# A change to a kernel

A Trainium2 kernel in raw Bass. Each change is traced through the code before it is run; then its result is given, and at the end why.

## The inputs

From the reference program:

~~~python
D_MODEL = 1024
BATCH = 1
SEQ = 128
DEPTH = 2
DEC_BATCH = 1
DEC_SEQ = 512
PAST_LEN = 128
GRID_W = 64
CHUNK = 64
N_DIR = 2
N_EVEN = (DEPTH + 1) // 2
N_ODD = DEPTH // 2
ALPHA = (2.0 * DEPTH) ** 0.25
BETA = (8.0 * DEPTH) ** -0.25
H_A = 4
DK_A = 128
DV_A = 128
H_B = 4
DK_B = 128
DV_B = 128
W_A = H_A * DV_A
W_B = H_B * DV_B
EVEN_SIZES = (H_A * DK_A, H_A * DK_A, W_A, W_A, N_DIR * H_A, N_DIR * H_A, H_B * DK_B, H_B * DK_B, W_B, W_B)
EVEN_SPLITS = [int(s) for s in np.cumsum(EVEN_SIZES)[:-1]]
EVEN_IN = int(sum(EVEN_SIZES))
D_INNER = 2 * D_MODEL
P_C = 64
H_C = D_INNER // P_C
G_C = 4
J_C = H_C // G_C
N_C = 128
D_CONV = 5
CONV_DIM = D_INNER + 2 * G_C * N_C
ODD_IN = D_INNER + CONV_DIM + N_DIR * H_C
N_KEYS = 128
N_EXPERTS = N_KEYS * N_KEYS
H_P = 8
D_QK = 256
D_HALF = D_QK // 2
TOPK = 16
PEER_BLOCK = 128
kernel_name = 'bidir_mlstm_retnet_ssd_peer_prefix_trunk'
~~~

The reference program's inputs, by name, type and shape:

~~~text
x_prompt: float32 [1, 128, 1024]
x_sample: float32 [1, 512, 1024]
c: float32 [1, 1024]
c_ctx: float32 [1024]
state_mlstm_C: float32 [1, 1, 2, 4, 128, 128]
state_mlstm_n: float32 [1, 1, 2, 4, 128]
state_mlstm_m: float32 [1, 1, 2, 4]
state_ret: float32 [1, 1, 2, 4, 128, 128]
state_ssd: float32 [1, 1, 2, 32, 64, 128]
w_mod: float32 [2, 1024, 6144]
b_mod: float32 [2, 6144]
ln1_g: float32 [2, 1024]
ln1_b: float32 [2, 1024]
ln2_g: float32 [2, 1024]
ln2_b: float32 [2, 1024]
even_w_in: float32 [1, 1024, 4112]
mlstm_i_bias: float32 [1, 2, 4]
mlstm_f_bias: float32 [1, 2, 4]
ret_log_decay: float32 [1, 2, 4]
even_gn_a: float32 [1, 4, 128]
even_gn_b: float32 [1, 4, 128]
even_w_out: float32 [1, 1024, 1024]
odd_w_in: float32 [1, 1024, 5184]
odd_conv_w: float32 [1, 5, 3072]
odd_conv_b: float32 [1, 3072]
odd_dt_bias: float32 [1, 2, 32]
odd_a_log: float32 [1, 2, 32]
odd_d: float32 [1, 32]
odd_norm_w: float32 [1, 2048]
odd_w_out: float32 [1, 2048, 1024]
peer_w_q: float32 [2, 1024, 2048]
peer_sub_keys: float32 [2, 8, 2, 128, 128]
peer_u: float32 [2, 16384, 1024]
peer_v: float32 [2, 16384, 1024]
~~~

## The kernel

This version passes the check below. Parts that the changes do not touch are left out, as marked.

~~~python
import numpy as np
import concourse.bass as bass
from concourse import mybir
from contextlib import ExitStack
D = 1024
P = 128
SEQ, DEC = 128, 512
T = SEQ + DEC
NT = T // P
KD = D // P
DEPTH = 2
GRID_W = 64
# ... lines 13 to 15 left out
DH = 128
W_A = NH * DH
D_INNER = 2 * D
P_C, N_C, G_C, J_C = 64, 128, 4, 8
H_C = G_C * J_C
D_CONV = 5
CONV_DIM = D_INNER + 2 * G_C * N_C
GC = J_C * P_C
# ... lines 24 to 26 left out
SLICE = 256
NSLOT = 8
# ... lines 29 to 44 left out
class Chain:
    def __init__(self, eng, sem):
        self.eng, self.sem, self.n = eng, sem, 0
    def do(self, ins):
        ins.then_inc(self.sem, 1)
        self.n = self.n + 1
    def settle(self):
        self.eng.wait_ge(self.sem, self.n)
    def link(self, ins):
        self.do(ins)
        self.settle()
def trunk(nc, a, o, upto):
# ... lines 57 to 62 left out
    AX = mybir.AxisListType.X
    stages = ["mod", "even", "peer0", "odd", "peer1"]
    run = stages[: stages.index(upto) + 1] if upto else stages
    ctx = ExitStack()
    def sb(name, shape, dt=f32, scope=None):
        return (scope or ctx).enter_context(nc.sbuf_tensor(name, shape, dt))
    def sem(name):
        return ctx.enter_context(nc.semaphore(name))
    x = sb("x", [P, NT, D])
    wsc = ExitStack()
    wideR = sb("wideR", [P, 2 * NT * D], f32r, scope=wsc)
    wsc.close()
# ... lines 75 to 77 left out
    ident = sb("ident", [P, P])
# ... lines 79 to 86 left out
    PS = ctx.enter_context(nc.psum_tensor("PS", [P, 8, 512], f32))
# ... lines 88 to 94 left out
    rx = ExitStack()
    ringR = sb("ringR", [P, NSLOT * KD * SLICE], f32r, scope=rx)
    oL = sb("oL", [P, KD, T], f32r, scope=rx)
    rx.close()
    W = KD * SLICE
# ... lines 100 to 105 stand in the diff
    base = ExitStack()
    mrow = sb("mrow", [2, NMOD], scope=base)
    bmod = wide[0:2, 4 * D:4 * D + NMOD]
    base.close()
    ev = ExitStack()
# ... lines 111 to 138 left out
    ev.close()
# ... lines 140 to 143 left out
    ln = ExitStack()
    rowsB = sb("rowsB", [P, 4, D], scope=ln)
    ln.close()
    od = ExitStack()
    xs = sb("xs", [P, NT, GC], scope=od)
# ... lines 149 to 154 stand in the diff
    cacc = sb("cacc", [P, 2, T + 2], scope=od)
    sx = EP[:].rearrange("p a j t -> p a (j t)")[:, :, 0:T]
    dtc = sb("dtc", [P, NT, 2, H_C], scope=od)
    av = sb("av", [P, NT, 2, H_C], scope=od)
    nac = sb("nac", [P, NT, 2, H_C], scope=od)
    wup = sb("wup", [P, NT, 2, H_C], scope=od)
    win = sb("win", [P, NT, 2, H_C], scope=od)
    dcy = sb("dcy", [P, NT, 2, H_C], scope=od)
    tri = sb("tri", [P, 2, P], scope=od)
    maskB = sb("maskB", [P, 2, P], bf16, scope=od)
# ... lines 165 to 172 stand in the diff
    zt = sb("zt", [P, 2, SLICE], scope=oz)
    nw = sb("nw", [P, 2 * KD], scope=oz)
    ssq = sb("ssq", [P, NT], scope=oz)
    rowsO = sb("rowsO", [P, 4, D], scope=oz)
    oz.close()
    y = wide[:, :].rearrange("p (n d) -> p n d", n=NT)
    mx.close()
    pu = ExitStack()
# ... lines 181 to 190 left out
    pu.close()
    KB = 256
    us = ExitStack()
# ... lines 194 to 201 left out
    us.close()
    cs = ExitStack()
# ... lines 204 to 210 left out
    cs.close()
    hs_ = ExitStack()
# ... lines 213 to 216 left out
    hs_.close()
# ... lines 218 to 240 left out
    pv.close()
# ... lines 242 to 248 left out
    products = sem("products")
    slot_full = [sem(f"slot_full{i}") for i in range(NSLOT)]
# ... lines 251 to 268 left out
    odd_loaded, dt_abs, dt_sp, a_ready, ac_ready, seg_exp = (sem(n) for n in
        ("odd_loaded", "dt_abs", "dt_sp", "a_ready", "ac_ready", "seg_exp"))
    pad_filled, conv_done, act_done, tr_evac, oexp_ready, op_ready, skip_ready, y_intra = (sem(n) for n in
        ("pad_filled", "conv_done", "act_done", "tr_evac", "oexp_ready", "op_ready", "skip_ready", "y_intra"))
    inter_done, xw_ready, upd_done, hst_loaded, hst_stored, z_silu, z_used, ssq_done, yt_v, yt_a, oo_evac = (sem(n) for n in
        ("inter_done", "xw_ready", "upd_done", "hst_loaded", "hst_stored", "z_silu", "z_used", "ssq_done", "yt_v", "yt_a", "oo_evac"))
# ... lines 275 to 277 left out
        ("act_gelu", "a_stored", "hot_ready", "g_evac", "g_stored", "w_ready", "acc_done", "iota_ready"))
    a_stored, g_stored = [a_stored, sem("a_stored1")], [g_stored, sem("g_stored1")]
    ev_consts, od_consts, dm_ready, decay_exp, alog_exp, nw_loaded, rr_ready = (sem(n) for n in
# ... lines 281 to 286 stand in the diff
        ("lo_u", "lo_v", "idx_ready", "v_evac"))
    gat_full = [sem(f"gat_full{i}") for i in range(NGAT)]
    a0_full = [sem(f"a0_full{i}") for i in range(8)]
# ... lines 290 to 292 left out
    at = {}
    slices = []
    uses = [0] * NSLOT
# ... lines 296 to 300 left out
    def tile_of(step, d):
        return step if d == 0 or step == 0 else NT - step
    def first_on(step, d):
        t = tile_of(step, d)
# ... lines 305 to 307 left out
    def earlier(u):
        s, h, d = UNITS[u]
        return [j for j in range(u) if UNITS[j][1] == h and tile_of(UNITS[j][0], UNITS[j][2]) == tile_of(s, d)][-1]
    def bc(v, n):
        return v.unsqueeze(len(v.shape)).broadcast_to(list(v.shape) + [n])
# ... lines 313 to 326 left out
    with ctx, nc.Block() as block:
        @block.tensor
        def _(pe):
            state = {"n": 0, "slice": 0}
            def done(ins, label):
                ins.then_inc(products, 1)
                state["n"] = state["n"] + 1
                at[label] = state["n"]
# ... lines 335 to 557 left out
            def peer(l):
# ... lines 559 to 611 left out
                for b in range(N_KEYS):
                    if b == B0:
                        for t in range(1, NT):
# ... lines 615 to 620 left out
                            done(nc.tensor.transpose(gP[:, 0, (t - 1) * P:t * P], hkt[:, t, 2, :], ident[:]), ("hk", l, t))
# ... lines 622 to 634 left out
                for m in range(NV_T - 2):
# ... lines 636 to 640 left out
                    done(last, ("vm", l, m))
# ... lines 642 to 646 left out
                for t in range(NT - 1):
                    if t >= 2:
                        values(NV_T - 2, t)
                    done(values(NV_T - 1, t), ("vt", l, t))
                at["vm", l, NV_T - 1] = at["v_end", l] = state["n"]
            def odd():
# ... lines 653 to 660 left out
                done(last, ("dt",))
                release_split(0, ("dt",))
                pe.wait_ge(a_ready, 1)
                for t in range(NT):
                    for d in range(2):
                        c = (t * 2 + d) * H_C
# ... lines 667 to 672 stand in the diff
                    q, j = g * 6 + m, 1 + g * 3 + m // 2
                    if m % 2 == 0:
                        ws[0] = take_split(j, a["w_xbc"][g, m // 2])
                    wh, wl = ws[0]
# ... lines 677 to 685 left out
                    done(last, ("xbc", g, m))
                    if m % 2 == 1:
                        release_split(j, ("xbc", g, m))
                def gate_branch(s, t):
# ... lines 690 to 698 left out
                    done(last, ("z", s, t))
                    if t == NT - 1:
                        release_split(13 + s, ("z", s, NT - 1))
                for g in range(G_C):
                    for m in range(7):
                        if m < 6 and (g == 0 or m > 0):
                            features(g, m)
                        mm = m - 1
                        if 0 <= mm < 5:
                            qq = g * 6 + mm
                            src = sx[:, mm % 2, :] if mm < 4 else BC[:, 0, :]
# ... lines 710 to 715 stand in the diff
                            for t in range(NT):
                                b = 4 + 2 * (n % 2) + (t == NT - 1)
                                last = nc.tensor.transpose(PS[:, b, (t % 4) * P:(t % 4 + 1) * P], src[:, t * P:(t + 1) * P], ident[:])
                            done(last, ("xt", g, mm))
# ... lines 720 to 722 left out
                    def between(s, d):
                        t = tile_of(s, d)
                        n, nu = (g * 4 + s - 1) * 2 + d, (g * 4 + s) * 2 + d
                        if s > 0:
                            if n >= 1:
                                pe.wait_ge(inter_done, n)
                            if s > 1:
                                pe.wait_ge(upd_done, nu - 1)
                            done(nc.tensor.matmul(PS[:, 2, :], BC[:, 1, t * P:(t + 1) * P], hst[:, d, :], start=True, stop=True),
                                 ("inter", g, s, d))
                        if s < NT - 1:
# ... lines 734 to 752 stand in the diff
                                         start=True, stop=True).then_inc(products, 1)
# ... lines 754 to 768 stand in the diff
                                features(g + 1, 0)
                            else:
# ... lines 771 to 783 stand in the diff
                    pe.wait_ge(inter_done, (g + 1) * 8)
                    pe.wait_ge(upd_done, (g + 1) * 8)
                for s in range(D_INNER // SLICE):
                    for t in range(NT):
                        if s or t >= 2:
                            gate_branch(s, t)
                pe.wait_ge(y_intra, G_C * NT)
                pe.wait_ge(z_used, D_INNER // SLICE * NT)
                for k in range(2 * KD):
# ... lines 793 to 796 left out
                    for t in range(NT):
                        dst = PS[:, b, 0:P] if t == 0 else PS[:, b + 1, (t - 1) * P:t * P]
                        last = nc.tensor.transpose(dst, y[:, t, k * P:(k + 1) * P], ident[:])
                    done(last, ("yt", k))
                pe.wait_ge(yt_v, 2 * KD)
                pe.wait_ge(yt_a, 2 * KD)
                for t in range(NT):
# ... lines 804 to 812 left out
                    done(last, ("oo", t))
# ... lines 814 to 824 left out
        def _(ve):
            V = nc.vector
            ch = Chain(ve, vec_chain)
            do, link, settle = ch.do, ch.link, ch.settle
# ... lines 829 to 871 left out
            def layer_norm(n, rows, gated):
# ... lines 873 to 875 left out
                for i in range(NT + 1):
                    if i < NT:
                        part, evac, count = gated(i)
                        V.scalar_tensor_tensor(halves(x[:, i, :]), halves(x[:, i, :]), ALPHA, part, ALU.mult, ALU.add).then_inc(evac, 1)
# ... lines 880 to 888 left out
                    if t >= 0:
                        ve.wait_ge(ln_normed, n * NT + t + 1)
                        ins = V.tensor_tensor(x[:, t, :], x[:, t, :], rows[0], ALU.mult)
                        if t < NT - 1:
                            ins.then_inc(x_scaled, 1)
                        else:
                            link(ins)
                            ve.wait_ge(x_tile, (n + 1) * (NT - 1))
                            V.tensor_tensor(x[:, t, :], x[:, t, :], rows[1], ALU.add).then_inc(x_ready, 1)
                ve.wait_ge(x_ready, n + 2)
            def even():
# ... lines 900 to 951 left out
                for fam in range(2):
# ... lines 953 to 999 left out
                    for i in range(NU + 3):
# ... lines 1001 to 1027 left out
                        num, inter = PS[:, 2 + u % 2, 0:width], PS[:, 2 + u % 2, 256:256 + width]
# ... lines 1029 to 1071 left out
                    hv = lambda t, h: f[:, t, fam * W_A + h * DH:fam * W_A + (h + 1) * DH]
# ... lines 1073 to 1094 left out
                def gated(t):
                    ve.wait_ge(products, at["eo", t])
                    part = PS[:, 2 * (t % 4):2 * (t % 4) + 2, :]
# ... lines 1098 to 1100 left out
            def peer(l):
# ... lines 1102 to 1187 left out
                def hots(q, half):
# ... lines 1189 to 1196 left out
                    else:
                        settle()
                        link(V.tensor_tensor(hots_[q % 3][:, 1], one, bc(gP[:, 0, ts], N_KEYS), ALU.mult))
                        V.tensor_tensor(hots_[q % 3][:, 2], one, bc(gP[:, 1, ts], N_KEYS), ALU.mult).then_inc(hot_ready, 1)
# ... lines 1201 to 1259 left out
                def gated(t):
# ... lines 1261 to 1264 left out
                    part = PS[:, 2 * t - 2:2 * t, :]
                    link(V.tensor_tensor(part, part, rowsP[3].rearrange("p (c d) -> p c d", c=2), ALU.mult))
                    return part, v_evac, l * 4 + t
                layer_norm(2 * l + 1, rowsP, gated)
            def odd():
                weight_low(0)
                weight_low(1)
                modulated(2)
# ... lines 1273 to 1278 stand in the diff
                                     brow[:, 0, :].unsqueeze(1).broadcast_to([P, NT, 64]), ALU.add))
                V.scalar_tensor_tensor(fl(av), fl(dtc), -1.0, fl(dtc), ALU.mult, ALU.max).then_inc(dt_abs, 1)
                ve.wait_ge(dt_sp, 1)
# ... lines 1282 to 1287 stand in the diff
                do(V.tensor_copy(fl(win), ac))
# ... lines 1289 to 1297 stand in the diff
                        if m < 6:
                            q = g * 6 + m
                            ve.wait_ge(pad_filled, q + 1)
                            if q >= 2:
                                ve.wait_ge(act_done, q - 1)
                            acc = cacc[:, q % 2, :]
                            w0 = g * 6 + m
                            link(V.tensor_scalar(acc, cpad[:, q % 2, 0:T + 2], cw[:, w0, 0:1], None, ALU.mult))
                            for j in range(1, D_CONV):
                                ins = V.scalar_tensor_tensor(acc, cpad[:, q % 2, j:j + T + 2], cw[:, w0, j:j + 1], acc, ALU.mult, ALU.add)
# ... lines 1308 to 1310 left out
                        mm = m - 1
                        if 0 <= mm < 5:
                            n = g * 5 + mm
                            ve.wait_ge(products, at["xt", g, mm])
                            dst = xs[:, :, mm * P:(mm + 1) * P] if mm < 4 else Btok[:, :, :]
# ... lines 1316 to 1320 left out
                    def between(s, d):
                        t = tile_of(s, d)
                        n, nu = (g * 4 + s - 1) * 2 + d, (g * 4 + s) * 2 + d
                        yt = y[:, t, g * GC:(g + 1) * GC]
                        if s > 0:
# ... lines 1326 to 1334 stand in the diff
                                if g >= 1:
# ... lines 1336 to 1343 stand in the diff
                    for t in range(NT):
# ... lines 1345 to 1358 stand in the diff
                        if (g * 4 + t) * 2 > 0 and t > 0:
                            ve.wait_ge(inter_done, (g * 4 + t) * 2)
                        V.tensor_tensor(yt, yt, PS[:, 7, :], ALU.add).then_inc(y_intra, 1)
                    ve.wait_ge(y_intra, g * NT + NT)
                    ve.wait_ge(inter_done, 8 * (g + 1))
                    ve.wait_ge(upd_done, 8 * (g + 1))
                for s in range(D_INNER // SLICE):
                    for t in range(NT):
                        n = s * NT + t
                        ve.wait_ge(z_silu, n + 1)
                        yt = y[:, t, s * SLICE:(s + 1) * SLICE]
                        V.tensor_tensor(yt, yt, zt[:, n % 2, :], ALU.mult).then_inc(z_used, 1)
# ... lines 1371 to 1373 left out
                for k in range(2 * KD):
                    ve.wait_ge(products, at["yt", k])
# ... lines 1376 to 1379 left out
                def gated(t):
                    ve.wait_ge(products, at["oo", t])
                    part = PS[:, 2 * (t % 4):2 * (t % 4) + 2, :]
                    link(V.scalar_tensor_tensor(part, part, ssq[:, t:t + 1], rowsO[:, 2 + (t > 0), :].rearrange("p (c d) -> p c d", c=2),
                                                ALU.mult, ALU.mult))
                    return part, oo_evac, t + 1
# ... lines 1386 to 1395 left out
        def _(act):
            S = nc.scalar
            ch = Chain(act, act_chain)
            do, link, settle = ch.do, ch.link, ch.settle
# ... lines 1400 to 1412 left out
            def tile_high(t):
# ... lines 1414 to 1416 left out
                S.activation(oH[:, :, tt], hT[:, :, tt], ACT.Copy).then_inc(hs_hi, 1)
            def weight_high(j):
# ... lines 1419 to 1422 left out
                S.activation(oHi[j % 2][:, 0:w], ring[:, j % 3, 0:w], ACT.Copy).then_inc(hi_w, 1)
# ... lines 1424 to 1444 left out
            def layer_norm(n):
                for t in range(NT):
                    act.wait_ge(ln_stats, n * NT + t + 1)
                    S.activation(rstd[:, t:t + 1], mv[:, t, 1:2], ACT.Sqrt, bias=eps[:, 0:1]).then_inc(dev_ready, 1)
                    act.wait_ge(ln_factors, n * NT + t + 1)
                    S.activation(x[:, t, :], x[:, t, :], ACT.Identity, bias=nmr[:, t:t + 1], scale=rstd[:, t:t + 1]).then_inc(ln_normed, 1)
            def deviation(n_var, n):
                act.wait_ge(var_ready, n_var)
                S.activation(rstd[:, 0:n], mv[:, 0:n, 1], ACT.Sqrt, bias=eps[:, 0:1]).then_inc(dev_ready, 1)
# ... lines 1454 to 1475 left out
            def even():
# ... lines 1477 to 1482 left out
                for fam in range(2):
# ... lines 1484 to 1490 left out
                    if fam == 0:
                        act.wait_ge(gate_exp, 1)
                        link(S.activation(t1, t1, ACT.Exp, scale=-1.0))
                        S.activation(t1, t1, ACT.Ln, bias=1.0).then_inc(gate_act, 1)
                    for i in range(NH):
                        pair_out("k", i, kT[:, i, :], DH ** -0.5 if fam == 0 else 1.0)
                    if fam == 0:
# ... lines 1498 to 1501 left out
                        S.activation(DEC_, DEC_, ACT.Exp).then_inc(gates_done, 1)
# ... lines 1503 to 1508 left out
                    else:
                        act.wait_ge(even_loaded, 80)
                        S.activation(lg[:], lg[:], ACT.Exp).then_inc(diff_ready, 1)
# ... lines 1512 to 1518 left out
                    if fam == 0:
                        def inter_rows(u):
# ... lines 1521 to 1523 left out
                            S.activation(nd[:, u % (2 * GROUP), 0:DH + 1], PS[:, 2 + u % 2, 256:256 + DH + 1], ACT.Copy,
                                         scale=cols[:, tile_of(s, d), 1, d, h:h + 1]).then_inc(inter_ready, 1)
# ... lines 1526 to 1535 left out
                        for u in range(NU):
                            act.wait_ge(e_ready, u + 1)
                            S.activation(eb[:, u % NEB, :], eb[:, u % NEB, :], ACT.Exp).then_inc(exp_ready, 1)
# ... lines 1539 to 1581 left out
                for k in range(KD):
                    act.wait_ge(products, at["h", 4, k])
                    S.activation(hT[:, k, 0:P], PS[:, 2 * (k % 4), 0:P], ACT.Copy).then_inc(h_evac_a, 1)
                layer_norm(0)
            def peer(l):
                def tile_done(n):
                    return at["pq", l, 2 * n + 1] if n < 8 else at["a0", l, n - 8] if n < NU_T else at["vm", l, n - NU_T]
                def high(n):
# ... lines 1590 to 1592 left out
                    S.activation(wH[:, n % NSPLIT, :], raw[:, n % NRAW, :], ACT.Copy).then_inc(hi_ready, 1)
                kind = 2
                for t in range(NT):
# ... lines 1596 to 1611 left out
                    S.activation(hH[:, :, t * P:(t + 1) * P], htmp[t], ACT.Copy).then_inc(hh_ready, 1)
                for m in range(2 * H_P):
# ... lines 1614 to 1618 left out
                    S.activation(qb[:, m % 2, :].rearrange("p (a t) -> p a t", a=2), PS[:, 2 * (m % 2):2 * (m % 2) + 2, 0:HT],
                                 ACT.Copy).then_inc(q_evac, 1)
                def gate_half(q, c):
# ... lines 1622 to 1625 left out
                    S.activation(gst[:, s, :, first:first + 4].rearrange("p i t -> p t i"), gates_[:, 0], ACT.Copy).then_inc(g_high, 1)
                for b in range(N_KEYS):
# ... lines 1628 to 1640 left out
                    if b == B0 - 3:
                        act.wait_ge(sm_sub, l + 1)
                        S.activation(best, best, ACT.Exp).then_inc(sm_exp, 1)
# ... lines 1644 to 1658 left out
                    def weigh_high(hs):
# ... lines 1660 to 1662 left out
                        S.activation(WH[hs % 2], ab[hs % 2], ACT.Copy).then_inc(wh_ready, 1)
# ... lines 1664 to 1678 left out
            def odd():
# ... lines 1680 to 1687 left out
                S.activation(brow[:, 1, :], brow[:, 1, :], ACT.Exp).then_inc(alog_exp, 1)
                fl = lambda z: z[:].rearrange("p t d h -> p (t d h)")
                act.wait_ge(dt_abs, 1)
                link(S.activation(fl(av), fl(av), ACT.Exp, scale=-1.0))
                S.activation(fl(av), fl(av), ACT.Ln, bias=1.0).then_inc(dt_sp, 1)
# ... lines 1693 to 1699 stand in the diff
                        act.wait_ge(upd_done, 8 * g)
                    act.dma_start(hst[:], a["h0"][g]).then_inc(hst_loaded, 16)
                    for m in range(7):
                        mm = m - 1
                        if mm >= 0:
                            q = g * 6 + mm
                            act.wait_ge(conv_done, q + 1)
                            if mm < 4:
                                if mm >= 2:
                                    act.wait_ge(products, at["xt", g, mm - 2])
                                dst = sx[:, mm % 2, :]
                            else:
                                dst = BC[:, mm - 4, :]
                            do(S.activation(dst[:, 0:P], cacc[:, q % 2, 0:P], ACT.Silu, bias=cw[:, q, D_CONV:D_CONV + 1]))
                            S.activation(dst[:, P:T], cacc[:, q % 2, P + 2:T + 2], ACT.Silu, bias=cw[:, q, D_CONV:D_CONV + 1]).then_inc(act_done, 1)
                        if m < 6:
# ... lines 1716 to 1718 left out
                                act.wait_ge(conv_done, q - 1)
                            do(S.activation(cpad[:, q % 2, 2:2 + P], PS[:, 2 * (m % 2), 0:P], ACT.Copy))
                            do(S.activation(cpad[:, q % 2, 4 + P:4 + HT], PS[:, 2 * (m % 2), P:HT], ACT.Copy))
                            S.activation(cpad[:, q % 2, 4 + HT:4 + T], PS[:, 2 * (m % 2) + 1, 0:HT], ACT.Copy).then_inc(pad_filled, 1)
# ... lines 1723 to 1736 stand in the diff
                    act.wait_ge(upd_done, 8 * g + 2)
                    act.dma_start(o["new_ssd"][g], hout[:]).then_inc(hst_stored, 16)
                act.wait_ge(products, at["inter", G_C - 1, NT - 1, 1])
                act.wait_ge(inter_done, 8 * G_C)
                act.wait_ge(hst_stored, 16 * G_C)
                act.dma_start(nw[:], a["norm_w"]).then_inc(nw_loaded, 16)
                load_norms(2, rowsO[:, 0, :], rowsO[:, 1, :])
                load_gates(2, rowsO[:, 2:4, :])
                for s in range(D_INNER // SLICE):
                    for t in range(NT):
                        n = s * NT + t
                        act.wait_ge(products, at["z", s, t])
# ... lines 1749 to 1756 left out
                for k in range(2 * KD):
                    act.wait_ge(products, at["yt", k])
                    S.activation(yT[:, k, 0:P], PS[:, 2 * (k % 4), 0:P], ACT.Copy, scale=nw[:, k:k + 1]).then_inc(yt_a, 1)
# ... lines 1760 to 1762 left out
                S.activation(ssq[:], ssq[:], ACT.Sqrt, bias=eps[:, 0:1], scale=1.0 / D_INNER).then_inc(ssq_done, 1)
# ... lines 1764 to 1781 left out
        def _(pool):
            G = nc.gpsimd
            ch = Chain(pool, pool_chain)
            do, link, settle = ch.do, ch.link, ch.settle
            do(G.memset(ident[:], 0.0))
            do(G.memset(eps[:], EPS))
            link(G.memset(ones[:], 1.0))
            G.affine_select(out=ident[:], in_=ident[:], compare_op=ALU.not_equal, fill=1.0, base=0,
# ... lines 1790 to 1794 left out
            def layer_norm(n, rows):
                for t in range(NT - 1):
                    pool.wait_ge(x_scaled, n * (NT - 1) + t + 1)
                    G.tensor_tensor(x[:, t, :], x[:, t, :], rows[1], ALU.add).then_inc(x_tile, 1)
            def mod_add(s):
                pool.wait_ge(mod1_copied, s + 1)
                pool.wait_ge(bias_full, 16 * (s + 1))
                G.tensor_tensor(mch, mch, bch, ALU.add).then_inc(mod1_rows, 1)
            def even():
# ... lines 1804 to 1817 left out
                for fam in range(2):
# ... lines 1819 to 1830 left out
                    for u in range(NU - 2 * NH):
# ... lines 1832 to 1836 left out
                        G.tensor_scalar(kw[:, u % 2, :], ktok[:, t, h, :], w, None, ALU.mult).then_inc(kw_ready, 1)
# ... lines 1838 to 1843 left out
                    G.tensor_tensor(og, og, gn[:, fam, :].unsqueeze(1).broadcast_to([P, NT, W_A]), ALU.mult).then_inc(og_ready, 1)
                layer_norm(0, [rowsB[:, 0, :], rowsB[:, 1, :]])
            def peer(l):
                pool.wait_ge(x_ready, 2 * l + 2)
                do(G.iota(icol0[:], [[0, 1]], base=0, channel_multiplier=N_KEYS * N_KEYS, allow_small_or_imprecise_dtypes=True))
                settle()
                G.iota(iota[:], [[1, N_KEYS]], base=0, channel_multiplier=0, allow_small_or_imprecise_dtypes=True).then_inc(iota_ready, 1)
                def low(n):
                    pool.wait_ge(hi_ready, l * NB + n + 1)
                    G.tensor_tensor(wL[:, n % NSPLIT, :], raw[:, n % NRAW, :], wH[:, n % NSPLIT, :].bitcast(f32), ALU.subtract).then_inc(lo_u, 1)
# ... lines 1854 to 1861 left out
                def fetch_act(k):
                    G.indirect_dma_start(A0[:, k:k + 1], None, in_=acts, in_offset=bass.IndirectOffsetOnAxis(ap=idxA[:, k:k + 1], axis=0)
# ... lines 1864 to 1866 left out
                for k in range(HK):
                    if k >= NGAT:
                        pool.wait_ge(acc_done, l * HK + k - NGAT + 1)
                    G.indirect_dma_start(ubuf[k % NGAT], None, in_=vrows, in_offset=bass.IndirectOffsetOnAxis(ap=idxV[:, k:k + 1], axis=0)
# ... lines 1871 to 1874 left out
            def odd():
                pool.wait_ge(x_ready, 3)
                for i in range(2):
                    do(G.memset(cpad[:, i, :], 0.0))
                do(G.memset(EP[:, :, 0, :], 0.0))
                settle()
                for d in range(2):
                    do(one_sided(EP[:, d, 0, :], EP[:, d, 0, :], d, NEG))
                do(G.tensor_copy(identB[:], ident[:]))
                settle()
# ... lines 1885 to 1890 stand in the diff
                        return G.tensor_tensor(y[:, t, g * GC:(g + 1) * GC].rearrange("p (j c) -> p j c", j=J_C),
                                               xs[:, t, :].rearrange("p (j c) -> p j c", j=J_C), bc(brow[:, 2, g * J_C:(g + 1) * J_C], P_C), ALU.mult)
                    for t in range(NT):
                        if t < NT - 1:
# ... lines 1895 to 1909 stand in the diff
            if "peer0" in run:
                peer(0)
            if "odd" in run:
# ... lines 1913 to 1986 left out
def layouts(i):
    c_ = np.ascontiguousarray
    def rows(w, ncol):
# ... lines 1990 to 2003 left out
    at = np.cumsum([0] + sizes)
    part = [w[:, at[n]:at[n + 1]] for n in range(10)]
# ... lines 2006 to 2073 left out
~~~

## The check

Each version is built for the chip and then run in the instruction-level simulator with its race detector on. The run must end, and the outputs must be finite and agree with the reference within bounds. A version can fail by a data race, a semaphore race, a deadlock, NaN or inf, wrong values, a read of memory that it has not written, or a refusal by the build. The simulator fills memory that was never written with NaN and refuses most reads of bytes that still belong to an earlier tile.

## Change 1, to the kernel above

~~~diff
--- before.py
+++ after.py
@@ -100,6 +100,10 @@
     oH = ringR[:, 3 * W:3 * W + KD * T].rearrange("p (k t) -> p k t", k=KD)
     oHi = [ringR[:, 3 * W + KD * T + i * W:3 * W + KD * T + (i + 1) * W] for i in range(2)]
     oLo = [ringR[:, i * W:(i + 1) * W] for i in range(3)]
+    bx = ExitStack()
+    sb("band_pad", [P, NSLOT * KD * SLICE - 1024], scope=bx)
+    bandA = sb("bandA", [P, 8, 2, P], bf16, scope=bx)
+    bx.close()
     mx = ExitStack()
     ring = sb("ring", [P, NSLOT, KD * SLICE], scope=mx)
     hT = sb("hT", [P, KD, T], scope=mx)
@@ -149,6 +153,9 @@
     BC = sb("BC", [P, 2, T], scope=od)
     Btok = sb("Btok", [P, NT, N_C], scope=od)
     hst = sb("hst", [P, 2, GC], scope=od)
+    px = ExitStack()
+    pieces = sb("pieces", [P, 2 * NT * P], bf16, scope=px)
+    px.close()
     hout = sb("hout", [P, 2, GC], scope=od)
     EP = sb("EP", [P, 2, J_C, P], scope=od)
     cpad = sb("cpad", [P, 2, T + 8], scope=od)
@@ -165,8 +172,17 @@
     identB = sb("identB", [P, P], bf16, scope=od)
     brow = sb("brow", [P, 3, 2 * H_C], scope=od)
     cw = sb("cw", [P, 24, D_CONV + 1], scope=od)
-    otmp = sb("otmp", [P, GC], scope=od)
-    xw = sb("xw", [P, GC], scope=od); print("end", xw); sb("padx", [P, 660], scope=od)
+    xw = sb("xw", [P, 2, GC], scope=od)
+    nacl = sb("nacl", [P, NT, 2, H_C], scope=od)
+    bandB = sb("bandB", [P, 2, 2, P], bf16, scope=od)
+    selB = sb("selB", [P, H_C // 2], bf16, scope=od)
+    selw = sb("selw", [P, H_C // 2], scope=od)
+    parity = sb("parity", [P, 2], scope=od)
+    later_piece = sb("later_piece", [P, 2], scope=od)
+    band = [bandA[0:96, i] for i in range(8)] + [bandB[0:96, i] for i in range(2)]
+    M = cacc[:].rearrange("p a t -> p (a t)")[:, 0:J_C * P].rearrange("p (j t) -> p j t", j=J_C)
+    ident96 = ident[0:96, 0:96]
+    av3 = EP[:].rearrange("p a j t -> p (a j t)")[:, 0:2 * NT * 3 * H_C].rearrange("p (n c) -> p n c", n=2 * NT)
     od.close()
     oz = ExitStack()
     yT = sb("yT", [P, 2 * KD, T], scope=oz)
@@ -281,6 +297,10 @@
         ("ev_consts", "od_consts", "dm_ready", "decay_exp", "alog_exp", "nw_loaded", "rr_ready"))
     ln_stats, ln_factors, ln_normed, x_scaled, x_tile = (sem(n) for n in ("ln_stats", "ln_factors", "ln_normed", "x_scaled", "x_tile"))
     t0_added = sem("t0_added")
+    band_ready, piece_rest, piece_high, sum_ready, hst_scaled = (sem(n) for n in
+        ("band_ready", "piece_rest", "piece_high", "sum_ready", "hst_scaled"))
+    SELECTORS, BANDS = 1, 2
+    PARITY, AV3, REST, LOG_DT = 1, 2, 3, 5
     rows_moved, g_high, act0_gelu = sem("rows_moved"), sem("g_high"), sem("act0_gelu")
     a0_stored = [sem("a0_stored0"), sem("a0_stored1")]
     lo_u, lo_v, idx_ready, v_evac = (sem(n) for n in
@@ -667,6 +687,13 @@
                         nc.tensor.matmul(PS[:, 1, c:c + H_C], tri[:, d, :], av[:, t, d, :], start=True, stop=True)
                 last = nc.tensor.matmul(PS[:, 2, 0:NT * 64], ones[:], av[:].rearrange("p t d h -> p (t d h)"), start=True, stop=True)
                 done(last, ("acum",))
+                pe.wait_ge(piece_rest, AV3)
+                for t in range(NT):
+                    for d in range(2):
+                        c = (t * 2 + d) * P
+                        last = nc.tensor.matmul(PS[0:96, 5 + c // 512, c % 512:c % 512 + P],
+                                                av3[:, t * 2 + d], tri[:, d, :], start=True, stop=True)
+                done(last, ("rows",))
                 pe.wait_ge(ac_ready, 1)
                 ws = {}
                 def features(g, m):
@@ -710,6 +737,8 @@
                             pe.wait_ge(act_done, qq + 1)
                             if g and mm == 0:
                                 pe.wait_ge(y_intra, g * NT)
+                            if g == 0 and mm == 0:
+                                pe.wait_ge(piece_high, 3)
                             n = g * 5 + mm
                             if n >= 2:
                                 pe.wait_ge(tr_evac, n - 1)
@@ -734,19 +763,21 @@
                             pe.wait_ge(xw_ready, nu + 1)
                             if nu >= 1:
                                 pe.wait_ge(upd_done, nu)
-                            done(nc.tensor.matmul(PS[:, 3, :], Btok[:, t, :], xw[:, :], start=True, stop=True), ("upd", g, s, d))
+                            done(nc.tensor.matmul(PS[:, 3, :], Btok[:, t, :], xw[:, nu % 2, :], start=True, stop=True), ("upd", g, s, d))
                     def segment(t, d):
                         n = g * NT + t
+                        if n == 0:
+                            pe.wait_ge(band_ready, BANDS)
                         if n >= 1:
-                            pe.wait_ge(oexp_ready, 2 * (n - 1) + d + 1)
-                        for j in range(J_C):
+                            pe.wait_ge(oexp_ready, 2 * (n - 1) + (2 - d))
+                        for j in range(0, J_C, 4):
                             bank = seg_bank[d] + j // 4
-                            if j % 4 == 0:
-                                nc.tensor.matmul(PS[:, bank, :].rearrange("p (a t) -> p a t", a=4), identB[:],
-                                                 maskB[:, d, :].unsqueeze(1).broadcast_to([P, 4, P]), start=True, stop=False)
-                            last = nc.tensor.matmul(PS[:, bank, (j % 4) * P:(j % 4 + 1) * P],
-                                                    av[:, t, d, g * J_C + j:g * J_C + j + 1].broadcast_to([P, P]),
-                                                    tri[:, d, :], start=False, stop=(j % 4 == 3))
+                            nc.tensor.matmul(PS[:, bank, :].rearrange("p (a t) -> p a t", a=4), identB[:],
+                                             maskB[:, d, :].unsqueeze(1).broadcast_to([P, 4, P]), start=True, stop=False)
+                            for i in range(2):
+                                q = (g * J_C + j) // 2 + i
+                                last = nc.tensor.matmul(PS[:, bank, i * 256:(i + 1) * 256].rearrange("p (b t) -> p b t", b=2),
+                                                        selB[0:96, q:q + 1].broadcast_to([96, P]), band[t * 2 + d], start=False, stop=(i == 1))
                         done(last, ("seg", g, t, d))
                     def scores(t):
                         nc.tensor.matmul(PS[:, 4, 0:P], BC[:, 0, t * P:(t + 1) * P], BC[:, 1, t * P:(t + 1) * P],
@@ -754,15 +785,15 @@
                         state["n"] += 1
                         at["cb", g, t] = state["n"]
                     pe.wait_ge(hst_loaded, 16 * (g + 1))
+                    segment(0, 1)
                     segment(0, 0)
-                    segment(0, 1)
                     scores(0)
                     for i in range(NT):
                         n = g * NT + i
                         between(i, 0)
                         if i < NT - 1:
+                            segment(i + 1, 1)
                             segment(i + 1, 0)
-                            segment(i + 1, 1)
                         if i == NT - 1:
                             pe.wait_ge(oexp_ready, 2 * n + 2)
                             if g < G_C - 1:
@@ -771,13 +802,12 @@
                                 gate_branch(0, 0)
                                 gate_branch(0, 1)
                         between(i, 1)
-                        pe.wait_ge(op_ready, 2 * n + 2)
+                        pe.wait_ge(op_ready, n + 1)
                         if n >= 1:
                             pe.wait_ge(y_intra, n)
                         for j in range(J_C):
-                            for d in range(2):
-                                last = nc.tensor.matmul(PS[:, 7, j * P_C:(j + 1) * P_C], EP[:, d, j, :], xs[:, i, j * P_C:(j + 1) * P_C],
-                                                        start=(d == 0), stop=(d == 1))
+                            last = nc.tensor.matmul(PS[:, 7, j * P_C:(j + 1) * P_C], M[:, j, :], xs[:, i, j * P_C:(j + 1) * P_C],
+                                                    start=True, stop=True)
                         done(last, ("intra", g, i))
                         if i < NT - 1:
                             scores(i + 1)
@@ -1273,6 +1303,8 @@
                 tile_low(NT - 1)
                 ve.wait_ge(alog_exp, 1)
                 ve.wait_ge(od_consts, 1)
+                ve.wait_ge(band_ready, SELECTORS)
+                V.tensor_reduce(parity[0:96, :], ident96.rearrange("p (q b) -> p b q", b=2), AX, ALU.add).then_inc(piece_rest, 1)
                 fl = lambda z: z[:].rearrange("p t d h -> p (t d h)")
                 ve.wait_ge(products, at["dt",])
                 link(V.tensor_tensor(dtc[:].rearrange("p t d h -> p t (d h)"), PS[:, 0, 0:NT * 64].rearrange("p (t n) -> p t n", t=NT),
@@ -1282,6 +1314,9 @@
                 link(V.scalar_tensor_tensor(fl(dtc), fl(dtc), 0.0, fl(av), ALU.max, ALU.add))
                 V.scalar_tensor_tensor(av[:].rearrange("p t d h -> p t (d h)"), dtc[:].rearrange("p t d h -> p t (d h)"), -1.0,
                                        brow[:, 1, :].unsqueeze(1).broadcast_to([P, NT, 64]), ALU.mult, ALU.mult).then_inc(a_ready, 1)
+                ve.wait_ge(a_ready, 1)
+                V.tensor_copy(av3.rearrange("p n (r h) -> p n r h", r=3),
+                              av[:].rearrange("p t d h -> p (t d) h").unsqueeze(2).broadcast_to([P, 2 * NT, 3, H_C])).then_inc(piece_rest, 1)
                 ve.wait_ge(products, at["acum",])
                 ac = PS[:, 1, 0:NT * 64]
                 do(V.tensor_scalar(fl(nac), ac, -1.0, None, ALU.mult))
@@ -1289,9 +1324,15 @@
                 do(V.tensor_copy(fl(dcy), PS[:, 2, 0:NT * 64]))
                 settle()
                 link(V.tensor_tensor(fl(wup), fl(dcy), fl(nac), ALU.add))
-                V.tensor_copy(otmp[:, 0:1], nac[:, 0, 0, 0:1]).then_inc(ac_ready, 1)
+                V.tensor_scalar(fl(nacl), fl(dtc), 1.2e-38, None, ALU.max).then_inc(ac_ready, 1)
+                rows = PS[0:96, 5:8, :].rearrange("p b n -> p (b n)")[:, 0:2 * NT * P]
+                ve.wait_ge(band_ready, SELECTORS)
+                for i in range(2):
+                    ve.wait_ge(piece_high, i + 1)
+                    V.scalar_tensor_tensor(rows, pieces[0:96, :], later_piece[0:96, i:i + 1], rows, ALU.mult, ALU.add).then_inc(piece_rest, 1)
                 ve.wait_ge(seg_exp, 1)
                 link(V.tensor_tensor(fl(wup), fl(wup), fl(dtc), ALU.mult))
+                V.tensor_tensor(fl(nacl), fl(nacl), fl(nac), ALU.add).then_inc(piece_rest, 1)
                 for g in range(G_C):
                     hs = slice(g * J_C, (g + 1) * J_C)
                     for m in range(7):
@@ -1326,9 +1367,9 @@
                             ve.wait_ge(products, at["inter", g, s, d])
                             if n > 0:
                                 ve.wait_ge(inter_done, n)
-                            link(V.tensor_tensor(otmp[:].rearrange("p (j c) -> p j c", j=J_C), PS[:, 2, :].rearrange("p (j c) -> p j c", j=J_C),
-                                                 bc(win[:, t, d, hs], P_C), ALU.mult))
-                            V.tensor_tensor(yt, yt, otmp[:], ALU.add).then_inc(inter_done, 1)
+                            part = PS[:, 2, :].rearrange("p (j c) -> p j c", j=J_C)
+                            link(V.tensor_tensor(part, part, bc(win[:, t, d, hs], P_C), ALU.mult))
+                            V.tensor_tensor(yt, yt, PS[:, 2, :], ALU.add).then_inc(inter_done, 1)
                         if s < NT - 1:
                             ve.wait_ge(products, at["upd", g, s, d])
                             if s == 0:
@@ -1336,8 +1377,7 @@
                                     ve.wait_ge(hst_stored, 16 * g)
                                 V.tensor_copy(hout[:, d, :], PS[:, 3, :]).then_inc(upd_done, 1)
                             else:
-                                hv = hst[:, d, :].rearrange("p (j c) -> p j c", j=J_C)
-                                link(V.tensor_tensor(hv, hv, bc(dcy[:, t, d, hs], P_C), ALU.mult))
+                                ve.wait_ge(hst_scaled, (g * 3 + s - 1) * 2 + d + 1)
                                 V.tensor_tensor(hst[:, d, :], hst[:, d, :], PS[:, 3, :], ALU.add).then_inc(upd_done, 1)
                     ve.wait_ge(tr_evac, g * 5 + 5)
                     ve.wait_ge(skip_ready, g + 1)
@@ -1345,14 +1385,8 @@
                         n = g * NT + t
                         between(t, 0)
                         ve.wait_ge(products, at["cb", g, t])
-                        for d in range(2):
-                            ve.wait_ge(oexp_ready, 2 * n + d + 1)
-                            for j in range(J_C):
-                                last = V.scalar_tensor_tensor(EP[:, d, j, :], EP[:, d, j, :], dtc[:, t, d, g * J_C + j:g * J_C + j + 1],
-                                                              PS[:, 4, 0:P], ALU.mult, ALU.mult)
-                                if j < J_C - 1:
-                                    do(last)
-                            last.then_inc(op_ready, 1)
+                        ve.wait_ge(sum_ready, n + 1)
+                        V.tensor_tensor(M, EP[:, 0], PS[:, 4, 0:P].unsqueeze(1).broadcast_to([P, J_C, P]), ALU.mult).then_inc(op_ready, 1)
                         between(t, 1)
                         yt = y[:, t, g * GC:(g + 1) * GC]
                         ve.wait_ge(products, at["intra", g, t])
@@ -1693,7 +1727,14 @@
                 act.wait_ge(ac_ready, 1)
                 do(S.activation(fl(win), fl(win), ACT.Exp))
                 do(S.activation(fl(dcy), fl(dcy), ACT.Exp))
-                S.activation(fl(wup), fl(wup), ACT.Exp).then_inc(seg_exp, 1)
+                rows = PS[0:96, 5:8, :].rearrange("p b n -> p (b n)")[:, 0:2 * NT * P]
+                act.wait_ge(products, at["rows",])
+                S.activation(pieces[0:96, :], rows, ACT.Copy).then_inc(piece_high, 1)
+                do(S.activation(fl(wup), fl(wup), ACT.Exp))
+                for i in range(2):
+                    act.wait_ge(piece_rest, REST + i)
+                    S.activation(pieces[0:96, :], rows, ACT.Copy).then_inc(piece_high, 1)
+                S.activation(fl(nacl), fl(nacl), ACT.Ln).then_inc(seg_exp, 1)
                 for g in range(G_C):
                     if g:
                         act.wait_ge(products, at["inter", g - 1, NT - 1, 1])
@@ -1723,14 +1764,18 @@
                             if m % 2 == 0:
                                 weight_high(2 + g * 3 + m // 2)
                     for t in range(NT):
-                        for d in range(2):
-                            n = (g * NT + t) * 2 + d
+                        n = g * NT + t
+                        for d in (1, 0):
                             act.wait_ge(products, at["seg", g, t, d])
-                            if t:
-                                act.wait_ge(products, at["intra", g, t - 1])
+                            if n == 0 and d == 1:
+                                act.wait_ge(piece_rest, LOG_DT)
+                            if n and d == 1:
+                                act.wait_ge(sum_ready, n)
+                            if n and d == 0:
+                                act.wait_ge(op_ready, n)
                             for j in range(J_C):
                                 last = S.activation(EP[:, d, j, :], PS[:, seg_bank[d] + j // 4, (j % 4) * P:(j % 4 + 1) * P], ACT.Exp,
-                                                    bias=nac[:, t, d, g * J_C + j:g * J_C + j + 1])
+                                                    bias=nacl[:, t, d, g * J_C + j:g * J_C + j + 1])
                                 if j < J_C - 1:
                                     do(last)
                             last.then_inc(oexp_ready, 1)
@@ -1885,6 +1930,24 @@
                 do(G.tensor_copy(maskB[:], EP[:, :, 0, :]))
                 do(one_sided(tri[:, 0, :], ones[:], 0, 0.0))
                 one_sided(tri[:, 1, :], ones[:], 1, 0.0).then_inc(od_consts, 1)
+                do(G.memset(later_piece[:], 0.0))
+                do(G.memset(selw[:], 0.0))
+                do(G.memset(parity[:], 0.0))
+                settle()
+                link(G.memset(later_piece[32:64, 0:1], -1.0))
+                link(G.memset(later_piece[64:96, :], -1.0))
+                for i in range(6):
+                    link(G.tensor_tensor(selw[0:96, :], selw[0:96, :], ident96[:, i // 2 * 32 + i % 2:(i // 2 + 1) * 32:2], ALU.add))
+                G.tensor_copy(selB[:], selw[:]).then_inc(band_ready, 1)
+                pool.wait_ge(piece_high, 3)
+                pool.wait_ge(piece_rest, PARITY)
+                for b in range(2):
+                    p3 = pieces[0:96, :].rearrange("p (n t) -> p n t", t=P)
+                    do(G.tensor_scalar(bandA[0:96, :, b, :], p3[:, 0:8, :], parity[0:96, b:b + 1], None, ALU.mult))
+                    last = G.tensor_scalar(bandB[0:96, :, b, :], p3[:, 8:10, :], parity[0:96, b:b + 1], None, ALU.mult)
+                    if b == 0:
+                        do(last)
+                last.then_inc(band_ready, 1)
                 for g in range(G_C):
                     pool.wait_ge(tr_evac, g * 5 + 5)
                     def skip(t):
@@ -1895,15 +1958,30 @@
                             do(skip(t))
                         else:
                             skip(t).then_inc(skip_ready, 1)
-                    for s in range(NT - 1):
+                    def weighted(s, d):
+                        t = tile_of(s, d)
+                        nu = (g * 4 + s) * 2 + d
+                        if nu >= 2:
+                            gg, ss = divmod((nu - 2) // 2, 4)
+                            pool.wait_ge(products, at["upd", gg, ss, nu % 2])
+                        G.tensor_tensor(xw[:, nu % 2, :].rearrange("p (j c) -> p j c", j=J_C), xs[:, t, :].rearrange("p (j c) -> p j c", j=J_C),
+                                        bc(wup[:, t, d, g * J_C:(g + 1) * J_C], P_C), ALU.mult).then_inc(xw_ready, 1)
+                    def decayed(s, d):
+                        t = tile_of(s, d)
+                        hv = hst[:, d, :].rearrange("p (j c) -> p j c", j=J_C)
+                        pool.wait_ge(products, at["inter", g, s, d])
+                        G.tensor_tensor(hv, hv, bc(dcy[:, t, d, g * J_C:(g + 1) * J_C], P_C), ALU.mult).then_inc(hst_scaled, 1)
+                    weighted(0, 0)
+                    weighted(0, 1)
+                    for t in range(NT):
+                        n = g * NT + t
+                        pool.wait_ge(oexp_ready, 2 * n + 2)
+                        G.tensor_tensor(EP[:, 0], EP[:, 0], EP[:, 1], ALU.add).then_inc(sum_ready, 1)
                         for d in range(2):
-                            t = tile_of(s, d)
-                            nu = (g * 4 + s) * 2 + d
-                            if nu >= 1:
-                                gg, ss = divmod((nu - 1) // 2, 4)
-                                pool.wait_ge(products, at["upd", gg, ss, (nu - 1) % 2])
-                            G.tensor_tensor(xw[:].rearrange("p (j c) -> p j c", j=J_C), xs[:, t, :].rearrange("p (j c) -> p j c", j=J_C),
-                                            bc(wup[:, t, d, g * J_C:(g + 1) * J_C], P_C), ALU.mult).then_inc(xw_ready, 1)
+                            if 0 < t < NT - 1:
+                                decayed(t, d)
+                            if t < NT - 2:
+                                weighted(t + 1, d)
                 layer_norm(2, [rowsO[:, 0, :], rowsO[:, 1, :]])
             if "even" in run:
                 even()
~~~

### Trace

1. The diff in order:
- Scope `bx`: `bandA` (bf16) over the end of the ring area.
- Scope `px`: `pieces` (bf16, 2560 bytes) over `hout`.
- `otmp` and the pad go. `xw` doubles; `nacl`, `bandB`, `selB`, `selw`, `parity` and `later_piece` come. `M` is a view of `cacc`, `av3` a view of `EP`.
- Five semaphores with thresholds.
- PE: `rows` into banks 5-7, a `piece_high` wait before the first transposes, `xw` by parity, band matmuls, d=1 before d=0, one `M` matmul per head.
- VE: parity, `av3`, two residual passes, `nacl`, in-place inter product in bank 2, `hst_scaled` wait, one multiply into `M`.
- Act: three `pieces` copies, Ln, new waits around the exponentials.
- Pool: selector and band setup, weighting, decay, the EP sum.

2. Does `bandA` meet live ring data? The ring area has 8·8·256 = 16384 floats and W = 2048. `band_pad` takes 15360, so `bandA` holds floats 15360..16383, which is 7.5W to 8W. `oLo` ends at 3W, `oH` at 5.5W, `oHi` at 7.5W. Disjoint.

3. Space in scope `od`, in floats: xs 0-2560, BC -3840, Btok -4480, hst -5504, hout -6528, EP -8576, cpad -9872, cacc -11156, six gate tensors -13080, tri -13336, maskB -13464, identB -13528, brow -13720, cw -13864. Before: otmp, xw and 660 of pad end at 15548. Now xw ends at 14888, nacl 15208, bandB 15464, and the small ones near 15498. The scope does not grow.

4. Do the pieces come out right? `av3` is written by VE after `a_ready` and `od_consts`, so Pool's mask use of EP is past. It raises `piece_rest` to 2 = AV3, on which PE waits. `rows` fills 10·128 = 1280 columns: banks 5, 6 and half of 7. Act copies high (`piece_high` 1); VE subtracts on partitions 32-95 (`piece_rest` 3); Act copies after REST = 3; VE subtracts on 64-95 (4); Act copies after 4 (`piece_high` 3). Partitions 0-31, 32-63 and 64-95 then hold high, middle and low. LOG_DT = 5 is the `nacl` add. All `piece_rest` increments come from VE alone.

5. Selectors: `selw[p,q]` is 1 for p mod 32 in {2q, 2q+1}; parity separates the two. With g=0, j=4, i=1, q=3: columns 256-511 of the second bank hold heads 6 and 7, as Act reads them. Memsets start at partitions 32 and 64 and are settled before use. The operands are 96 partitions of bf16, with a full-bank start before them.

6. Is `hout` written while `pieces` is read? The first write needs product upd(0,0,0). PE issues that after `segment(0, 1)` waited on `band_ready` 2, which Pool raises after its reads. Ordered. The first `sx` write, over `av3`, is by Act after the `rows` product. Ordered too.

7. Exponentials. Act raises `oexp_ready` to 2n+1 for d=1 and 2n+2 for d=0. PE's wait `2 * (n - 1) + (2 - d)` gives 1 and 2 at n=1, 39-2=37 and 38 at n=19; each matches the release of that direction's banks. EP[:,1] is rewritten after `sum_ready` n (Pool read it), EP[:,0] after `op_ready` n (VE read it). PE's intra matmuls no longer read EP, so dropping Act's intra wait costs nothing there. Ln takes values of at least 1.2e-38, a normal number, after which the bias is nac + ln dt.

8. State and deadlock. `xw` slot nu%2 waits for upd of nu-2; nu=8 gives divmod(3,4), the d=0 product of s=3, g=0. `decayed` runs for t=1..3, giving `hst_scaled` counts 1..6 per group against `(g * 3 + s - 1) * 2 + d + 1`. Its wait on inter(g,s,d) covers the PE read and, through PE's `upd_done` wait, VE's previous update. Pool's wait for `oexp_ready` 2n+2 needs only `sum_ready` n and `op_ready` n. No cycle appears. The in-place bank 2 product has one PSUM tensor input, and PE's next use waits on `inter_done`.

9. `M` in `cacc`: 1024 of 1284 floats, od offsets 9872..10895. Within a group VE writes M(t) after product intra(t-1), and conv of the next group follows `y_intra`. Those are ordered. What else lives at those offsets later? Scope `oz` opens after `od.close()` at the same base: yT 16·640 = 10240, zt -10752, nw -10768, ssq -10773, then rowsO. So zt, nw, ssq and the beginning of rowsO all lie inside `M`; nw covers M's elements 880..895, the tail of head 6.

10. Who orders the load of nw after the last read of M? The Act queue has `act.wait_ge(products, at["inter", G_C - 1, NT - 1, 1])`, `act.wait_ge(inter_done, 8 * G_C)`, `act.wait_ge(hst_stored, 16 * G_C)`, then `act.dma_start(nw[:], a["norm_w"])`. On PE in the last trip (g=3, i=4), `between(i, 1)` yields that inter product, and only afterwards come `op_ready` 20, `y_intra` 19 and the matmuls on `M[:, j, :]`, ending in product intra(3,4). The inter product is therefore earlier than the reads.

11. Might `inter_done` 32 cover it? VE writes M, then runs `between(t, 1)` (which raises 32), then waits for product intra. So 32 proves M was written, not that PE read it. `hst_stored` concerns Act's own DMAs, whose last store waits on `upd_done` 26. Act's last-tile waits are seg, `sum_ready` 19 and `op_ready` 19; none names intra(3,4). No printed wait orders the PE reads before the DMA writes of nw.

12. The start of rowsO shares the exposure. Act's first gate write to zt waits for product z(0,0), also issued before intra(3,4); its other waits are left out. Before the change the last matmuls read EP, under yT and written only after later waits, and `cacc` was idle by then, so the old waits sufficed.

13. Weighing: the piece protocol, bands, EP reuse and state updates close. The reuse of `cacc` as `M` leaves PE's last-tile reads unordered against the DMA into nw, and against rowsO. Even if timing usually lets PE read first, nothing forces it, and a detector working from ordering should report it on every schedule. The forecast is a data race in SBUF at the end of the last group.

Verdict before the run: it fails with a data race (chance of passing: 14 in 100).

### Result

The version failed with a data race.

~~~text
RaceCondition: Single-core race (core 0)
WRITE(nw) without proper synchronization with prior op READ(cacc) which is PE instruction #12705, but this WRITE is only synchronized with PE instructions through #12698. The current op is SDMA packets on HWDGE queue of Activation (qActDynamicHW) engines 0,1,2,3,4,5,6,7,8,9,10,11,12,13,14,15 (#202 on engine 0).
Prior Instruction I-14327 :  PE Matmult out=[dt.float32@PS_set+3968:[[4096, 128], [1, 64]]] in=[dt.float32@xs_set+2432:[[2560, 128], [1, 64]], dt.float32@cacc_set+768:[[1284, 128], [1, 128]]] start_tensor_calc=True stop_tensor_calc=True tile_size=(128, 128) tile_position=(0, 0) 
Current Instruction I-36445 : ACT DMACopy wait:S[hst_stored]>=64 out=[dt.float32@nw_set:[[16, 128], [1, 16]]] in=[dt.float32@in_norm_w_set:[[16, 128], [1, 16]]] queue=qActDynamicHW mode=Copy oob_is_err=True cce_op=AluOpType.bypass single_packet=False ant_dge_precooked=True  update:S[nw_loaded]+=16
~~~

## Trying a fix

Steps 9 to 12 found it. Prior instruction I-14327 reads `cacc` at +768, head 6 of `M`; the DMA I-36445 writes `nw` synchronised through PE #12698, short of #12705. The Act queue must wait for product intra(3,4), which also protects `zt` and `rowsO`.

~~~diff
--- before.py
+++ after.py
@@ -1782,5 +1782,5 @@
                     act.wait_ge(upd_done, 8 * g + 2)
                     act.dma_start(o["new_ssd"][g], hout[:]).then_inc(hst_stored, 16)
-                act.wait_ge(products, at["inter", G_C - 1, NT - 1, 1])
+                act.wait_ge(products, at["intra", G_C - 1, NT - 1])
                 act.wait_ge(inter_done, 8 * G_C)
                 act.wait_ge(hst_stored, 16 * G_C)
~~~

PE raises `products` in order, so intra(3,4) implies the old inter product and every read of `M`. Its `op_ready` 20 and `y_intra` 19 need only exponentials that Act has already issued, so the later wait closes no cycle. Both z(0,0) and z(0,1) already preceded the old wait. The remaining risk is a fault hidden behind this one: the left-out norm and gate loads, the tail of the stage, or the values from the bf16 bands. Chance of passing: 86 in 100.

The patched version passed the check.

The pass confirms the cure: product intra(3,4) closes the last reads of `M`. It was not run on a chip. Act's loads and gate work now come after those matmuls. The "must" of the forecast is too strong: `y_intra` 20, which VE raises after product intra(3,4), would also cover the reads. The forecast's "need only exponentials that Act has already issued" is false: `op_ready` 20 also needs `ve.wait_ge(sum_ready, n + 1)`, raised by Pool. Pool waits there for `oexp_ready` 40, whose exponentials Act has issued before the new wait, so this adds no cycle. That the wait protects `zt` and `rowsO` rests partly on left-out lines.

## Why change 1 failed

The deciding rule, from the Trainium skill's architecture overview, is that engines run in parallel and only semaphores order them. The waits before an overwrite must therefore cover the last read, directly or through a later event ordered after it. The write of the operand or an earlier product does not show that the read is over.

Before the change PE's last matmuls read `EP`, which lies under `yT` and not under `nw`.

A chip could load `nw` over weights not yet read and spoil the product; not run.

The trace in hindsight. The forecast was right, by the real cause. Steps 9 to 11 decided it: `nw` on elements 880 to 895, the inter product ahead of the intra reads, and `inter_done` 32 proving only a write.

Step 8 is false in "needs only `sum_ready` n and `op_ready` n": Act also waits on `at["seg", g, t, d]`, and at n=0 on `piece_rest` 5. Its finding of no cycle stands, since the patched version passed.

Step 12's further exposures, `rowsO` and `zt`, are not named by the message. The new wait precedes those writes on the Act queue, as far as the printed lines show.

To carry over. When an operand moves into a buffer that a later scope overlays, find the writes of that scope that land on the operand's bytes. Check that each is ordered, directly or through a chain of waits, after the last read of those bytes, not merely after the operand's production or an earlier product of the same engine.
